# A change to a kernel

A Trainium2 kernel in raw Bass. Each change is traced through the code before it is run; then its result is given, and at the end why.

## The inputs

From the reference program:

~~~python
D_MODEL = 1024
BATCH = 1
SEQ = 512
DEPTH = 2
CHUNK = 64
N_MIXERS = 4
Q_BLOCK = 128
EPS = 1e-6
SUBLN_EPS = 1e-5
NEG = -1e30
N_BUCKETS = 32
MAX_DISTANCE = 128
N_ATT_HEADS = 8
DA_HEADS = N_ATT_HEADS
DA_DIM = D_MODEL // (2 * DA_HEADS)
DA_VDIM = 2 * DA_DIM
CONV_WIDTH = 31
SA_HEADS = N_ATT_HEADS
SA_DIM = D_MODEL // SA_HEADS
SA_LATENT = 256
IDX_HEADS = 8
IDX_DIM = 64
TOPK_MAX = 256
SA_QBLOCK = 64
SA_IN = D_MODEL + SA_LATENT + IDX_HEADS * IDX_DIM + IDX_DIM + IDX_HEADS
SG_CHUNK = 128
SG_WIDTH = 2 * D_MODEL
SG_GROUPS = 8
FFN_DIM = 2816
FFN_CONV = 3
kernel_name = "hybrid_streaming_interleaved_trunk"
~~~

The reference program's inputs, by name, type and shape:

~~~text
x: float32 [1, 512, 1024]
c: float32 [1, 1024]
rel_table: float32 [32, 8]
ada_w: float32 [2, 1024, 6144]
ada_b: float32 [2, 6144]
norm_g: float32 [2, 2, 1024]
final_g: float32 [1024]
da_w_in: float32 [1, 1024, 3072]
da_lam: float32 [1, 4, 64]
da_subln_g: float32 [1, 128]
da_w_out: float32 [1, 1024, 1024]
cv_w_pw1: float32 [1, 1024, 2048]
cv_b_pw1: float32 [1, 2048]
cv_w_dw: float32 [1, 31, 1024]
cv_b_dw: float32 [1, 1024]
cv_ln_g: float32 [1, 1024]
cv_ln_b: float32 [1, 1024]
cv_w_pw2: float32 [1, 1024, 1024]
cv_b_pw2: float32 [1, 1024]
sa_w_in: float32 [0, 1024, 1864]
sa_kv_g: float32 [0, 256]
sa_w_uk: float32 [0, 256, 8, 128]
sa_w_uv: float32 [0, 256, 8, 128]
sa_w_out: float32 [0, 1024, 1024]
sg_w_in: float32 [0, 1024, 4096]
sg_b_in: float32 [0, 4096]
sg_ln_g: float32 [0, 2048]
sg_ln_b: float32 [0, 2048]
sg_w_s: float32 [0, 8, 128, 128]
sg_b_s: float32 [0, 8, 128]
sg_w_out: float32 [0, 2048, 1024]
sg_b_out: float32 [0, 1024]
ff_w_up: float32 [2, 1024, 5632]
ff_w_dw: float32 [2, 3, 5632]
ff_b_dw: float32 [2, 5632]
ff_w_down: float32 [2, 2816, 1024]
~~~

## The kernel

This version passes the check below. Parts that the changes do not touch are left out, as marked.

~~~python
from contextlib import ExitStack
from math import exp
import numpy as np
import concourse.bass as bass
from concourse import mybir
F32 = mybir.dt.float32
F32R = mybir.dt.float32r
ALU = mybir.AluOpType
ACT = mybir.ActivationFunctionType
P = 128
D = 1024
S = 512
DK = D // P
HEADS = 8
HD = D // (2 * HEADS)
QT = S // P
CHUNK = 64
FF = 2816
FM = FF // P
# ... lines 20 to 30 left out
TRI = (0, 1, 3, 6, 10)
PARAMS = {}
PARAM_COLS = 0
for _name, _n in (("c", DK), ("ada_b", 96), ("norm_g", 32), ("final_g", DK), ("subln_g", 1),
                  ("b_pw1", 16), ("b_dw", 8), ("ln_g", 8), ("ln_b", 8), ("b_pw2", 8),
                  ("w_dw", 8 * TAPS), ("ff", 2 * FM * 8)):
    PARAMS[_name] = PARAM_COLS
    PARAM_COLS += _n
class Phase:
    def __init__(self, group, tile, per_group, groups):
        self.group, self.tile, self.per_group, self.groups = group, tile, per_group, groups
        self.bodies = groups // 2
    def chunks(self, j):
        return DOWN_K[j] if self in (DOWN0, DOWN1) else DK
# ... lines 45 to 48 left out
UP0 = OUT.after(2, FM)
DOWN0 = UP0.after(3, DK)
PW1 = DOWN0.after(2, DK)
PW2 = PW1.after(2, DK // 2)
UP1 = PW2.after(2, FM)
DOWN1 = UP1.after(3, DK)
HEAD_FROM_2 = Phase(2, 6, 3, HEADS - 2)
PW1_FROM_2 = Phase(PW1.group + 2, PW1.tile + 4, 2, DK - 2)
LATE0 = 4 + 8 * HEADS
# ... lines 58 to 64 stand in the diff
HI_AT = (0, 2 * DK, 3 * DK, 5 * DK)
POOL_TAPS, PE_TAPS = 7, 5
MORE_PE_TAPS = {6: 2, 7: 5}
def pe_taps_of(t):
    return PE_TAPS + MORE_PE_TAPS.get(t, 0)
PRODS = POOL_TAPS
SHIFT_TILES = 3
class Count:
# ... lines 73 to 81 left out
    def now(self, back=0):
        v = self.start + self.n - back
        return v + self.i * self.step if self.step else v
    def end_loop(self, bodies):
        assert self.n == self.step, (self.n, self.step)
        self.start += bodies * self.step
        self.step, self.i, self.n = 0, 0, 0
def trunk(nc, w_tiles, ada_w, params, x_in, consts, table, lam, scratch, out):
    with ExitStack() as ctx:
        cursor = [(nc.sbuf_base + 63) // 64 * 64]
        def at(name, shape, dtype, offset):
            return nc.alloc_sbuf_tensor_at(name, shape, dtype, offset=offset)
        offset_of = {}
        def sb(name, shape, dtype=F32):
            t = at(name, shape, dtype, cursor[0])
            offset_of[name] = cursor[0]
            cursor[0] += (4 * int(np.prod(shape[1:])) + 63) // 64 * 64
            return t
        def sem(name):
            return ctx.enter_context(nc.semaphore(name))
        x = sb("x", [P, DK, S])
        prm = sb("prm", [P, PARAM_COLS])
        mod = sb("mod", [P, 96])
        gain = sb("gain", [P, 4, DK])
        small = sb("small", [P, 64])
        cact = sb("cact", [P, DK])
# ... lines 108 to 113 stand in the diff
        h_base = cursor[0]
        h_hi = sb("h_hi", [P, DK, S], F32R)
        h_lo = sb("h_lo", [P, DK, S], F32R)
        pad_g = sb("pad_g", [P, S + 2])
        pad_v = sb("pad_v", [P, S + 2])
        tmp0 = sb("tmp0", [P, S])
        tmp1 = sb("tmp1", [P, S])
        rms = sb("rms", [P, S])
# ... lines 122 to 132 stand in the diff
        for n in ("q_hi", "q_lo", "k_hi", "k_lo"):
            qk[n] = sb(n, [P, 2, S], F32R)
        q_hi, q_lo, k_hi, k_lo = (qk[n] for n in ("q_hi", "q_lo", "k_hi", "k_lo"))
        v_t = sb("v_t", [P, S])
        v_hi = sb("v_hi", [P, QT, P], F32R)
        v_lo = sb("v_lo", [P, QT, P], F32R)
        bias = sb("bias", [P, HEADS, S])
# ... lines 140 to 143 left out
        o_base = cursor[0]
        o_t = sb("o_t", [P, HEADS, S])
        assert cursor[0] <= end
        acc = at("acc", [P, S], F32, offset_of["pad_g"])
        o_sq = at("o_sq", [P, S], F32, offset_of["pad_v"])
        tables = at("tables", [P, RELS_PAD + 2 * P], F32, o_base)
# ... lines 150 to 152 left out
        v_even = at("v_even", [P, S], F32, offset_of["v_hi"])
        v_odd = at("v_odd", [P, S], F32, offset_of["v_lo"])
        tab = at("tab", [N_BUCKETS, HEADS], F32, o_at)
        rel_rows = at("rel_rows", [HEADS, RELS_PAD], F32, o_at + 64)
        lam_t = at("lam_t", [P, 4, HD], F32, o_at + 64 + 4 * RELS_PAD)
        lam_p = at("lam_p", [P, 2, HD], F32, o_at + 64 + 4 * RELS_PAD + 16 * HD)
        first_sums = ((acc[:], v_t[:]), (v_even[:], v_odd[:]))
        ada_first = at("ada_first", [P, 4, 2, S], F32, qk_base)
        a_lo_at = offset_of["a_lo"]
# ... lines 162 to 168 stand in the diff
        acc_p = sb("acc_p", [P, 2, S])
        prod = sb("prod", [P, PRODS, S])
        sig = sb("sig", [P, S])
        diag = sb("diag", [P, 2, pe_taps_of(DK - 1), P])
        delta = sb("delta", [P, S])
        rstd = sb("rstd", [P, S])
        dev_sq = sb("dev_sq", [P, DK, S])
        assert cursor[0] <= end
        psum = ctx.enter_context(nc.psum_tensor("psum", [P, 8, S], F32))
        SC, PT, OB = 3, 5, 7
        first_turns = (tmp0[:], tmp1[:], pad_v[:, 2:S + 2])
        WARM = 3
        def turn(n, m):
            return psum[:, 4 + m % 3] if n else first_turns[m % 3]
        ACC_B, ACC_A, TAPS_PE, SHIFT_AT = 4, 5, 6, 7
        SUM_AT, SQ_AT = 0, 1
        DELTA_AT, RSTD_AT, SILU_AT = 4, 5, 6
# ... lines 186 to 191 left out
        ada_late_landed = [sem(f"ada_late_landed{n}") for n in range(4)]
# ... lines 193 to 215 left out
        ada_mm = sem("ada_mm")
        q_done, k_done, sc_done, pt_done = sem("q_done"), sem("k_done"), sem("sc_done"), sem("pt_done")
        o_done, ms_done, ysum_mm, dsq_mm = sem("o_done"), sem("ms_done"), sem("ysum_mm"), sem("dsq_mm")
        dve_step = sem("dve_step")
        dve_setup = sem("dve_setup")
        ada_used = sem("ada_used")
        sq_added = sem("sq_added")
        t_ready, h_ready = sem("t_ready"), sem("h_ready")
        sc_read = sem("sc_read")
# ... lines 225 to 233 left out
        def col(name, n=0):
            if isinstance(n, int):
                return prm[:, PARAMS[name] + n:PARAMS[name] + n + 1]
            return prm[:, bass.ds(n + PARAMS[name], 1)]
        def mcol(n):
            return mod[:, n:n + 1] if isinstance(n, int) else mod[:, bass.ds(n, 1)]
        def tile_of(t, n):
            return t[:, n, :] if isinstance(n, int) else t[:, bass.ds(n, 1), :].rearrange("p o s -> p (o s)")
        def f(t):
            return t.bitcast(F32)
        def lin(i, base, step):
            return base + step * i if isinstance(i, int) else i * step + base
        def piece(t, n):
            return t[n] if isinstance(n, int) else t[bass.ds(n, 1)].rearrange("o p n -> p (o n)")
# ... lines 248 to 252 left out
        def slot_of(ph, i, l):
            pg = ph.per_group
            if ph is OUT and isinstance(i, int) and i == 1 and l < 2:
                return 2 + 3 * l
            return 3 * (l // pg) + l % pg
        def z_of(i, mp):
            w = P * (i + 1)
            at_ = 2 * P * TRI[i] + mp * w
            return z[:, at_:at_ + w]
# ... lines 262 to 265 left out
        def _(sp):
            sp.dma_start(prm[:], params).then_inc(params_in, 16)
            for p in range(4):
                sp.dma_start(ada_first[:, p].rearrange("p k n -> p (k n)"), ada_w[p]).then_inc(ada_first_landed[p], 16)
                sp.dma_start(x[:, 2 * p:2 * p + 2], x_in[:, 2 * p:2 * p + 2]).then_inc(x_landed[p], 16)
                if p == 0:
                    sp.dma_start(tables[:], consts[:, 0:RELS_PAD + 2 * P]).then_inc(consts_in, 16)
            def load_tile(ph, i, l):
                pg = ph.per_group
                if not (isinstance(i, int) and ph.tile + 2 * pg * i + l < 2):
                    sp.wait_ge(lo_done, lin(i, ph.tile + l - 1, 2 * pg))
                words = ph.chunks(l % pg) * P
                buf = (ph.tile + l) % 2
                sp.dma_start(w_raw[:, buf].rearrange("p k n -> p (k n)")[:, 0:words],
                             piece(w_tiles, lin(i, ph.tile + l, 2 * pg))[:, 0:words]).then_inc(raw_landed[buf], 16)
            for p in range(4, 16):
# ... lines 282 to 284 left out
                sp.wait_ge(ada_used, 2 * (p - 3))
                sp.dma_start(ada_first[:, p % 4].rearrange("p k n -> p (k n)"), ada_w[p])\
# ... lines 287 to 289 left out
            def load_ada(it, c, n):
                if not (isinstance(it, int) and it == 0 and c == 0 and n < 2):
                    sp.wait_ge(ada_used, lin(it, 2 * (16 + 4 * c + n - 1), 16))
                sp.dma_start(ada_buf[:, n % 2].rearrange("p k n -> p (k n)"), piece(ada_w, lin(it, 16 + 4 * c + n, 8)))\
                  .then_inc(ada_landed[n % 2], 16)
            with sp.Fori(0, 3) as it:
# ... lines 296 to 301 left out
                for n in range(4):
                    if n < 2:
                        load_tile(OUT, 0, 2 * c + n)
                    load_ada(3, c, n)
            for l in range(4):
                load_tile(OUT, 1, l)
            def load_mid(i, n):
# ... lines 309 to 318 stand in the diff
            with sp.Fori(1, MID + 1) as i:
                for c in range(2):
                    for l in (2 * c, 2 * c + 1):
                        load_tile(UP0, i, l)
                    for n in (2 * c, 2 * c + 1):
                        load_mid(i - 1, n)
            with sp.Fori(MID + 1, UP0.bodies) as i:
                for l in range(4):
                    load_tile(UP0, i, l)
            for l in range(6):
                load_tile(DOWN0, 0, l)
            sp.wait_ge(used, DOWN0.group)
# ... lines 331 to 341 stand in the diff
            for ph in (PW2, UP1, DOWN1):
                with sp.Fori(0, ph.bodies) as i:
                    for l in range(2 * ph.per_group):
                        load_tile(ph, i, l)
            for m in range(DK):
                sp.wait_ge(t_ready, 4 * DK + m + 1)
                sp.dma_start(out[:, m], x[:, m]).then_inc(store, 16)
            sp.wait_ge(store, 16 * DK)
        @block.gpsimd
        def _(pool):
            nc.gpsimd.memset(ones[:], 1.0).then_inc(ones_ready, 1)
# ... lines 353 to 358 left out
            def conv_part(i, c):
# ... lines 360 to 362 left out
                nc.gpsimd.tensor_tensor(acc_p[:, c], prod[:, b % PRODS], prod[:, (b + 1) % PRODS],
                                        ALU.add).then_inc(pool_conv, 2)
                for n in range(2, POOL_TAPS):
                    pool.wait_ge(prod_ready, lin(i, b + n + 1, 2 * POOL_TAPS))
                    pool.wait_ge(pool_conv, lin(i, b + n, 2 * POOL_TAPS))
                    nc.gpsimd.tensor_tensor(acc_p[:, c], acc_p[:, c], prod[:, (b + n) % PRODS],
                                            ALU.add).then_inc(pool_conv, 1)
            def bias_copy(g, par):
                nc.gpsimd.tensor_copy(tmps[par][:], tile_of(bias, g)).then_inc(bias_ready, 1)
# ... lines 372 to 374 left out
            for h in range(HEADS):
                pool.wait_ge(pt_read, 3 + h)
                nc.gpsimd.tensor_tensor(bias[:, h, S - P:S], bias[:, h, S - P:S], mask, ALU.add)\
# ... lines 378 to 382 left out
            with pool.Fori(0, 3) as it:
                for c in range(2):
                    for j in range(3):
                        lo_tile(HEAD_FROM_2, it, 3 * c + j)
                    pool.wait_ge(sc_read, lin(it, SC0 + 8 * (c + 1), 16))
                    bias_copy(lin(it, c + 2, 2), c)
            for i in range(OUT.bodies):
                for l in range(4):
                    lo_tile(OUT, i, l)
            for ph in (UP0, DOWN0):
                with pool.Fori(0, ph.bodies) as i:
# ... lines 394 to 397 left out
            with pool.Fori(0, PW1.bodies - 1) as i:
# ... lines 399 to 402 left out
            for c in range(2):
                for l in (2 * c, 2 * c + 1):
                    lo_tile(PW2, 0, l)
                conv_part(PW1.bodies - 1, c)
# ... lines 407 to 412 left out
            for ph in (UP1, DOWN1):
                with pool.Fori(0, ph.bodies) as i:
# ... lines 415 to 417 left out
        def _(act):
# ... lines 419 to 422 left out
            nc.scalar.activation(cact[:], prm[:, PARAMS["c"]:PARAMS["c"] + DK], ACT.Silu).then_inc(act_setup, 1)
# ... lines 424 to 442 left out
            def load_table(function):
                nc.scalar.activation(sm(TABLE), ones[:, 0:1], function)
# ... lines 445 to 457 left out
            def hi_of_h(n, m):
                act.wait_ge(t_ready, 8 * n + m + 1)
                nc.scalar.activation(h_hi[:, m], turn(n, m), ACT.Identity,
                                     bias=mod[:, SHIFT[n] + m:SHIFT[n] + m + 1]).then_inc(h_hi_ready, 1)
# ... lines 462 to 502 left out
            def attend_act(it, c, splits, next_qk, highs=False):
                def exp_of(i, mp):
                    act.wait_ge(sc_read, lin(it, SC0 + 8 * c + 2 * i + mp + 1, 16))
# ... lines 506 to 553 left out
                nc.scalar.activation(tile_of(o_t, lin(it, c, 2)), psum[:, OB], ACT.Copy).then_inc(o_copied, 1)
# ... lines 555 to 558 left out
                for m in range(EARLY if isinstance(it, int) and c == 0 else 0):
# ... lines 560 to 567 left out
            with act.Fori(0, 3) as it:
# ... lines 569 to 573 left out
            def squares(i, c, base, per_group):
                for j in range(per_group):
# ... lines 576 to 578 left out
                    nc.scalar.activation(tmps[n % 2][:], tile_of(x, lin(i, n, 2 * per_group)),
                                         ACT.Square).then_inc(sq_ready, 1)
            def residual_phase(ph, then, base, per_group):
                if ph.bodies == 2:
# ... lines 583 to 586 left out
                else:
                    with act.Fori(0, ph.bodies - 1) as i:
# ... lines 589 to 591 left out
                for c in range(2):
                    if c:
                        load_table(ACT.Ln)
                    squares(ph.bodies - 1, c, base, per_group)
                    if then and c == 0:
                        split_group(then, 0, 0)
            def up_phase(ph, then, layer):
                def group(i, c, nxt):
                    w = [col("ff", lin(i, 8 * (FM * layer + c) + n, 16)) for n in range(8)]
                    m = lin(i, c, 2)
                    act.wait_ge(used, lin(i, ph.group + c + 1, 2))
                    if not (isinstance(i, int) and i == 0):
                        act.wait_ge(act_ready, lin(i, FM * layer + c - 1, 2))
# ... lines 605 to 610 left out
                    act.wait_ge(conv_g, lin(i, FM * layer + c + 1, 2))
                    nc.scalar.activation(psum[:, 2 * c], taps_g[c], ACT.Silu).then_inc(silu_done, 1)
                    split_tile(nxt[0], nxt[1], nxt[0].per_group * nxt[2] + 1)
                    act.wait_ge(gated, lin(i, FM * layer + c + 1, 2))
                    nc.scalar.activation(tile_of(a_hi, m), psum[:, 2 * c], ACT.Copy).then_inc(a_hi_done, 1)
# ... lines 616 to 620 left out
                with act.Fori(1, ph.bodies - 1) as i:
# ... lines 622 to 624 left out
                for c in range(2):
                    group(ph.bodies - 1, c, (then, 0, c))
            residual_phase(OUT, UP0, 0, 2)
            norm_act(1, UP0)
            up_phase(UP0, DOWN0, 0)
            residual_phase(DOWN0, PW1, DK, 1)
            norm_act(2, PW1)
            def conv_group(i, c, nxt, beside=()):
                act.wait_ge(used, lin(i, PW1.group + c + 1, 2))
                if not (isinstance(i, int) and i == 0 and c == 0):
# ... lines 635 to 638 left out
                if not (isinstance(i, int) and i == 0):
                    act.wait_ge(taps_mm, lin(i, c - 1, 2))
                for n in range(pe_taps_of(2 * i + c) if isinstance(i, int) else PE_TAPS):
# ... lines 642 to 645 left out
                for n in range(POOL_TAPS):
                    b = POOL_TAPS * c + n
                    if not (isinstance(i, int) and i == 0 and b < PRODS):
# ... lines 649 to 661 left out
            with act.Fori(1, PW1.bodies - 1) as i:
# ... lines 663 to 672 left out
            conv_group(PW1.bodies - 1, 0, (PW2, 0, 0))
            for n in range(1, 4):
                dev_square(n)
            conv_group(PW1.bodies - 1, 1, (PW2, 0, 1), [lambda n=n: dev_square(n) for n in range(4, DK - 1)])
# ... lines 677 to 685 left out
            for m in range(DK):
                at_ = psum[:, SILU_AT + m % 2]
# ... lines 688 to 690 left out
                nc.scalar.activation(at_, y[:, m], ACT.Silu, bias=col("ln_b", m)).then_inc(ln_silu, 1)
                act.wait_ge(ln_silu, m + 1)
                nc.scalar.activation(h_hi[:, m], at_, ACT.Copy).then_inc(h_hi_ready, 1)
# ... lines 694 to 696 left out
            residual_phase(DOWN1, None, 3 * DK, 1)
            norm_act(4)
        @block.tensor
        def _(pe):
            def mm3(dst, slot, k, rhs_hi, rhs_lo, first, last):
                nc.tensor.matmul(dst, w_hi[:, slot, k], rhs_hi, start=first, stop=False)
                nc.tensor.matmul(dst, w_hi[:, slot, k], rhs_lo, start=False, stop=False)
# ... lines 704 to 713 stand in the diff
            nc.tensor.matmul(psum[0:HEADS, PT, :], tab[:], onehot[:, 0:S], start=True, stop=True).then_inc(pt_done, 1)
            nc.tensor.matmul(psum[0:HEADS, PT + 1, 0:RELS_PAD - S], tab[:], onehot[:, S:RELS_PAD],
                             start=True, stop=True).then_inc(pt_done, 1)
            def square_sum(n, last):
                first = DK * (n + 1) - last
                pe.wait_ge(sq_added, first)
                nc.tensor.matmul(psum[:, OB], ones[:], rms[:], start=True, stop=False)
                for m in range(DK - last, DK):
                    pe.wait_ge(sq_ready, DK * n + m + 1)
                    nc.tensor.matmul(psum[:, OB], ones[:], tmps[m % 2][:], start=False,
                                     stop=(m == DK - 1)).then_inc(sq_added, 1)
            def keep_warm(n):
                with pe.Fori(0, n):
                    nc.tensor.matmul(psum[:, WARM, 0:P], ones[:], ones[:], start=True, stop=True)
            def first_ada(ch):
                pe.wait_ge(ada_used, 8 * (ch + 1))
                if ch >= 2:
                    pe.wait_ge(sc_read, ch - 1)
                ada_product(SC + ch % 2, *first_sums[ch % 2])
# ... lines 733 to 738 left out
            for m in range(DK):
                pe.wait_ge(sq_ready, m + 1)
                nc.tensor.matmul(psum[:, OB], ones[:], tmps[m % 2][:], start=(m == 0),
# ... lines 742 to 744 left out
            def head_products(it, c, steps, base=0):
# ... lines 746 to 749 left out
                if not (isinstance(it, int) and it == 0 and base + c == 0):
                    pe.wait_ge(qk_lo, lin(it, 2 * (c + base), 4))
                for k in range(DK):
                    if isinstance(it, int) and it == 0 and base + c == 0:
# ... lines 754 to 763 left out
                if not (isinstance(it, int) and it == 0 and base + c == 0):
# ... lines 765 to 771 left out
            def attention_steps(it, c):
                def scores(i):
# ... lines 774 to 776 left out
                    for mp in range(2):
                        pe.wait_ge(sc_read, lin(it, SC0 + 8 * c + 2 * i + mp - 1, 16))
# ... lines 779 to 787 left out
                def turn_v():
                    pe.wait_ge(v_copied, lin(it, c + 1, 2))
                    entry_free(0)
                    for j in range(QT):
                        last = nc.tensor.transpose(psum[:, PT, P * j:P * (j + 1)], v_t[:, P * j:P * (j + 1)], ident[:])
                    last.then_inc(pt_done, 1)
                def turn_p(i):
                    pe.wait_ge(p_ready, lin(it, 4 * c + i + 1, 8))
                    entry_free(1 + i)
                    for j in range(i + 1):
                        last = nc.tensor.transpose(psum[:, PT + (i + 1) % 2, P * j:P * (j + 1)],
                                                   z_of(i, 0)[:, P * j:P * (j + 1)], ident[:])
                    last.then_inc(pt_done, 1)
                def output():
                    pe.wait_ge(pt_read, lin(it, PT0 + 6 * c + 5, 12))
                    pe.wait_ge(ms_read, lin(it, c + 1, 2))
                    for j in range(QT):
# ... lines 805 to 807 left out
                        last = nc.tensor.matmul(dst, v_lo[:, j], pt_hi[:, j, P * j:S], start=False, stop=(j == QT - 1))
                    last.then_inc(o_done, 1)
                def ada():
                    pe.wait_ge(ada_used, lin(it, 8 * (CH0 + c + 1), 16))
                    entry_free(5)
                    ada_product(PT + 1, acc[:])
                def mean_square():
                    pe.wait_ge(o_squared, lin(it, c + 1, 2))
                    nc.tensor.matmul(psum[:, OB], ones[:], o_sq[:], start=True, stop=True).then_inc(ms_done, 1)
# ... lines 817 to 821 left out
            with pe.Fori(0, 3) as it:
# ... lines 823 to 825 left out
            def out_chunk(c, k):
# ... lines 827 to 829 left out
                for j in range(2):
                    last = mm3(psum[:, 2 * c + j], 3 * c + j, k, h_hi[:, k], h_lo[:, k], k == 0, k == DK - 1)
                if k == DK - 1:
                    last.then_inc(used, 1)
# ... lines 834 to 836 left out
            for gap, steps in sorted(attention_steps(3, 1).items()):
                for step in steps if gap != 14 else ():
                    step()
                for c, k in chunks[gap]:
                    if (c, k) == (1, 0):
                        pe.wait_ge(sc_read, SC0 + 8 * HEADS)
# ... lines 843 to 846 left out
            def pair(ph, i, c, ready=None, beside=()):
                weights_ready(ph, i, c, 2)
                for k in range(DK):
                    if ready is not None:
                        pe.wait_ge(h_ready, ready + k + 1)
                    for j in range(2):
                        last = mm3(psum[:, 2 * c + j], slot_of(ph, i, 2 * c + j), k, h_hi[:, k], h_lo[:, k],
# ... lines 854 to 857 left out
                last.then_inc(used, 1)
            def pairs(ph, ready, bank_sem, bank_at, bank_step):
# ... lines 860 to 862 left out
                if ph.bodies == 2:
# ... lines 864 to 867 left out
                with pe.Fori(1, ph.bodies) as i:
# ... lines 869 to 871 left out
            def down(ph, layer):
                def group(i, c):
                    weights_ready(ph, i, c, 3)
                    n = 0
                    for j in range(3):
                        for k in range(DOWN_K[j]):
                            if isinstance(i, int) and i == 0 and c == 0:
                                pe.wait_ge(act_ready, FM * layer + n + 1)
                            last = mm3(psum[:, 2 * c], 3 * c + j, k, a_hi[:, n], a_lo[:, n], n == 0, n == FM - 1)
                            n += 1
                    last.then_inc(used, 1)
                for c in range(2):
                    pe.wait_ge(act_ready, FM * (layer + 1) - 1 + c)
# ... lines 885 to 888 left out
            keep_warm(18)
            def late_ada(total, first, n):
                pe.wait_ge(ada_used, lin(n, 8 * (first + 1), 8))
                pe.wait_ge(sc_read, lin(n, LATE0 + first - MID_CH, 1))
                ada_product(4, total[:])
# ... lines 894 to 898 left out
            with pe.Fori(1, MID + 1) as i:
                up0_pair(i, 0)
                late_ada(acc_mid, MID_CH, i - 1)
                up0_pair(i, 1)
            with pe.Fori(MID + 1, UP0.bodies) as i:
                for c in range(2):
                    up0_pair(i, c)
            group = down(DOWN0, 0)
            with pe.Fori(1, DOWN0.bodies) as i:
# ... lines 908 to 918 stand in the diff
                if t:
                    pe.wait_ge(y_ready, t + 2)
                for n in range(pe_taps_of(t)):
                    tap = POOL_TAPS + n
                    last = nc.tensor.matmul(psum[:, TAPS_PE], diag[:, t % 2, n], u_pad[:, t % 2, tap:tap + S],
                                            start=(n == 0), stop=(n == pe_taps_of(t) - 1))
                last.then_inc(taps_mm, 1)
            def shift_sum(m):
                pe.wait_ge(y_ready, m + 3)
                last = nc.tensor.matmul(psum[:, SHIFT_AT], ones[:], y[:, m], start=(m == 0),
                                        stop=(m == SHIFT_TILES - 1))
                if m == SHIFT_TILES - 1:
                    last.then_inc(ysum_mm, 1)
            def dev_sums(n):
# ... lines 933 to 937 left out
                if m >= SHIFT_TILES:
                    last = nc.tensor.matmul(psum[:, SUM_AT], ones[:], y[:, m], start=(n == 0), stop=(n == DK - 1))
                if n == DK - 1:
                    last.then_inc(ysum_mm, 1)
                pe.wait_ge(devsq_ready, n + 1)
                pe.wait_ge(shift_ready, 1)
                nc.tensor.matmul(psum[:, SQ_AT], ones[:], dev_sq[:, n], start=(n == 0),
                                 stop=(n == DK - 1)).then_inc(dsq_mm, 1)
            for t in range(DK):
# ... lines 947 to 952 stand in the diff
            pe.wait_ge(u_ready, DK - 1)
            for n in range(4):
                dev_sums(n)
            pe_taps(DK - 1)
            for n in range(4, DK):
                dev_sums(n)
            keep_warm(24)
            pairs(PW2, 4 * DK, x_done, 2 * DK, 2)
            square_sum(3, 2)
            keep_warm(18)
            pairs(UP1, 5 * DK, act_ready, FM, 1)
            group = down(DOWN1, 1)
            with pe.Fori(1, DOWN1.bodies) as i:
# ... lines 966 to 970 left out
        def _(dve):
# ... lines 972 to 975 left out
            def lambda_sums():
# ... lines 977 to 979 left out
                dve.wait_ge(dve_step, own.now())
                V.reduce_sum(sm(LSUM, 2), lam_p[:], mybir.AxisListType.X).then_inc(dve_setup, 1)
                V.tensor_scalar(sm(SUB_G), col("subln_g"), 1.0 - LAMBDA_INIT, None, ALU.mult).then_inc(o_normed, 1)
            def add_squares(n, buf):
                dve.wait_ge(sq_ready, n)
                V.tensor_tensor(rms[:], rms[:], tmps[buf][:], ALU.add).then_inc(sq_added, 1)
            dve.wait_ge(dve_step, own.now())
            def ada_part(buf, k, total, first_at):
                scalar = cact[:, k:k + 1]
                if k == 0:
                    V.tensor_scalar(total, buf, scalar, None, ALU.mult).then_inc(ada_used, 1)
                else:
                    dve.wait_ge(ada_used, first_at)
                    V.scalar_tensor_tensor(out=total, in0=buf, scalar=scalar, in1=total,
                                           op0=ALU.mult, op1=ALU.add).then_inc(ada_used, 1)
            def first_chunk(ch):
                for n in range(4):
                    p = 4 * ch + n
                    dve.wait_ge(ada_first_landed[p % 4], 16 * (p // 4 + 1))
                    for kk in range(2):
                        k, total = 2 * n + kk, first_sums[ch % 2][kk]
                        if k == 0 and ch >= 2:
                            dve.wait_ge(ada_mm, ch - 1)
                        if n == 0:
                            V.tensor_scalar(total, ada_first[:, p % 4, kk], cact[:, k:k + 1], None, ALU.mult)\
                             .then_inc(ada_used, 1)
                        else:
                            dve.wait_ge(ada_used, 2 * p + kk - 1)
                            V.scalar_tensor_tensor(out=total, in0=ada_first[:, p % 4, kk], scalar=cact[:, k:k + 1],
                                                   in1=total, op0=ALU.mult, op1=ALU.add).then_inc(ada_used, 1)
            def first_out(ch):
                to = FIRST_AT[ch]
                dve.wait_ge(ada_mm, ch + 1)
                V.tensor_tensor(mod[:, to:to + 4], psum[:, SC + ch % 2, 0:4],
                                prm[:, PARAMS["ada_b"] + to:PARAMS["ada_b"] + to + 4], ALU.add).then_inc(sc_read, 1)
            def gain_of(n, lo, hi):
                s, g = SHIFT[n] + DK, PARAMS["norm_g"] + DK * n
                V.tensor_scalar(gain[:, n, lo:hi], mod[:, s + lo:s + hi], 1.0, None, ALU.add)\
                 .then_inc(dve_step, own.tick())
                dve.wait_ge(dve_step, own.now())
                V.tensor_tensor(gain[:, n, lo:hi], gain[:, n, lo:hi], prm[:, g + lo:g + hi], ALU.mult)\
                 .then_inc(dve_step, own.tick())
                dve.wait_ge(dve_step, own.now())
            def norm_tiles(n, lo, hi):
                for m in range(lo, hi + 1):
                    if m < hi:
                        if m >= 3:
                            dve.wait_ge(h_ready, HI_AT[n] + m - 2)
                        V.scalar_tensor_tensor(out=turn(n, m), in0=x[:, m], scalar=gain[:, n, m:m + 1],
# ... lines 1029 to 1034 stand in the diff
                                               in1=f(h_hi[:, m - 1]), op0=ALU.add, op1=ALU.subtract)\
                         .then_inc(h_ready, 1)
            dve.wait_ge(act_setup, 1)
            first_chunk(0)
            lambda_sums()
            first_chunk(1)
            first_chunk(2)
            first_out(0)
            first_out(1)
            dve.wait_ge(sc_read, 2)
# ... lines 1045 to 1050 left out
            dve.wait_ge(sc_read, 4)
# ... lines 1052 to 1055 left out
            dve.wait_ge(dve_step, own.now())
            V.tensor_scalar(sm(NEG_LAM), sm(NEG_LAM), -LAMBDA_INIT, None, ALU.add).then_inc(dve_step, own.tick())
            def norm(n):
                if n < 4:
                    gain_of(n, 0, DK)
                dve.wait_ge(rms_ready, n + 1)
                if n < 4:
                    norm_tiles(n, 0, DK)
                    return
                for m in range(DK):
                    V.scalar_tensor_tensor(out=x[:, m], in0=x[:, m], scalar=col("final_g", m),
                                           in1=psum[:, OB], op0=ALU.mult, op1=ALU.mult).then_inc(t_ready, 1)
# ... lines 1068 to 1074 left out
            def logits(it, c, i):
# ... lines 1076 to 1079 left out
                for mp in range(2):
                    w = P * (i + 1)
                    V.tensor_tensor_reduce(z_of(i, mp), psum[:, SC + mp, 0:w],
                                           tmps[c % 2][:, S - w:S], -1.0, HUGE, ALU.add, ALU.min,
                                           sm(NM + 2 * i + mp)).then_inc(sc_read, 1)
# ... lines 1085 to 1087 left out
            def attend(it, c, next_qk, lows=False):
                def mix(i):
                    dve.wait_ge(exps, lin(it, 8 * c + 2 * i + 2, 16))
                    V.reciprocal(sm(RS + 2 * i, 2), sm(SM + 2 * i, 2)).then_inc(dve_step, own.tick())
                    dve.wait_ge(dve_step, own.now())
# ... lines 1093 to 1095 left out
                    dve.wait_ge(dve_step, own.now())
                    V.scalar_tensor_tensor(out=z_of(i, 0), in0=z_of(i, 0), scalar=sm(RS + 2 * i), in1=e1,
                                           op0=ALU.mult, op1=ALU.add).then_inc(p_ready, 1)
# ... lines 1099 to 1104 left out
                def ada(n):
                    dve.wait_ge(ada_landed[n % 2], lin(it, 16 * (2 * c + n // 2 + 1), 64))
                    for kk in range(2):
                        ada_part(ada_buf[:, n % 2, kk], 2 * n + kk, acc[:],
                                 lin(it, 8 * (CH0 + c) + 2 * n + kk, 16))
# ... lines 1110 to 1138 left out
                def rest_of_ada():
                    ada(3)
                    dve.wait_ge(ada_mm, lin(it, CH0 + c + 1, 2))
                    ch4 = lin(it, 4 * (CH0 + c), 8)
                    to = mod[:, ch4:ch4 + 4] if isinstance(it, int) else mod[:, bass.ds(ch4, 4)]
                    b4 = lin(it, PARAMS["ada_b"] + 4 * (CH0 + c), 8)
                    ab = prm[:, b4:b4 + 4] if isinstance(it, int) else prm[:, bass.ds(b4, 4)]
                    V.tensor_tensor(to, psum[:, PT + 1, 0:4], ab, ALU.add).then_inc(pt_read, 1)
# ... lines 1147 to 1150 left out
                for m in range(EARLY if isinstance(it, int) and c == 0 else 0):
# ... lines 1152 to 1154 left out
                o_g = tile_of(o_t, lin(it, c, 2))
# ... lines 1156 to 1162 left out
            with dve.Fori(0, 3) as it:
# ... lines 1164 to 1169 left out
            def clear_sum(n):
                dve.wait_ge(t_ready, DK * n)
                V.memset(rms[:], 0.0).then_inc(dve_step, own.tick())
                dve.wait_ge(dve_step, own.now())
# ... lines 1174 to 1178 left out
            def residual(i, c, ph, base, per_group, gate, last=False):
                dve.wait_ge(used, lin(i, ph.group + c + 1, 2))
                for j in range(per_group):
                    n = per_group * c + j
                    xt = tile_of(x, lin(i, n, 2 * per_group))
                    V.scalar_tensor_tensor(out=xt, in0=psum[:, 2 * c + j], scalar=mcol(lin(i, gate + n, 2 * per_group)),
                                           in1=xt, op0=ALU.mult, op1=ALU.add).then_inc(x_done, 1)
                if not last:
                    add_group(i, c, base, per_group)
            def ada_piece(buf, total, n, first_at):
                for kk in range(2):
                    ada_part(buf[:, kk], 2 * n + kk, total[:], first_at + (2 * n + kk))
            def mid_pieces(i, c):
# ... lines 1192 to 1204 stand in the diff
                    g, v = taps_g[c], taps_v[c]
                    dve.wait_ge(pad_ready, lin(i, 2 * (FM * layer + c) + 1, 4))
                    V.scalar_tensor_tensor(out=g[:, 1:S], in0=psum[:, 2 * c, 0:S - 1], scalar=w[1], in1=g[:, 1:S],
                                           op0=ALU.mult, op1=ALU.add).then_inc(dve_step, own.tick())
                    dve.wait_ge(pad_ready, lin(i, 2 * (FM * layer + c) + 2, 4))
                    V.scalar_tensor_tensor(out=v[:, 1:S], in0=psum[:, 2 * c + 1, 0:S - 1], scalar=w[5],
                                           in1=v[:, 1:S], op0=ALU.mult, op1=ALU.add).then_inc(dve_step, own.tick())
                    dve.wait_ge(dve_step, own.now(back=1))
                    V.scalar_tensor_tensor(out=g[:, 2:S], in0=psum[:, 2 * c, 0:S - 2], scalar=w[0], in1=g[:, 2:S],
                                           op0=ALU.mult, op1=ALU.add).then_inc(conv_g, 1)
                    dve.wait_ge(dve_step, own.now())
                    V.scalar_tensor_tensor(out=v[:, 2:S], in0=psum[:, 2 * c + 1, 0:S - 2], scalar=w[4],
                                           in1=v[:, 2:S], op0=ALU.mult, op1=ALU.add).then_inc(taps_done, 1)
                    dve.wait_ge(silu_done, lin(i, FM * layer + c + 1, 2))
                    dve.wait_ge(taps_done, lin(i, FM * layer + c + 1, 2))
                    V.tensor_tensor(psum[:, 2 * c], psum[:, 2 * c], v, ALU.mult).then_inc(gated, 1)
                    dve.wait_ge(a_hi_done, lin(i, FM * layer + c + 1, 2))
                    m = lin(i, c, 2)
                    V.tensor_tensor(tile_of(a_lo, m), psum[:, 2 * c], f(tile_of(a_hi, m)), ALU.subtract)\
                     .then_inc(act_ready, 1)
                if layer == 0:
                    group(0, 0)
                    mid_pieces(0, 0)
                    group(0, 1)
                    mid_pieces(0, 1)
                    own.loop(4)
# ... lines 1231 to 1243 stand in the diff
                with dve.Fori(first, FM // 2) as i:
                    own.body(i - first)
                    for c in range(2):
                        group(i, c)
                own.end_loop(FM // 2 - first)
            clear_sum(1)
            for i in range(OUT.bodies):
                for c in range(2):
                    residual(i, c, OUT, 0, 2, GATE[0], last=2 * i + c == 3)
# ... lines 1253 to 1274 stand in the diff
                V.memset(u_pad[:, c, 0:TAPS - 1], 0.0).then_inc(y_ready, 1)
            dve.wait_ge(y_ready, 2)
            def first_merge(t):
                dve.wait_ge(pool_conv, POOL_TAPS * (t + 1))
                dve.wait_ge(dve_step, own.now())
                V.tensor_tensor(y[:, t], psum[:, ACC_A], acc_p[:, t % 2], ALU.add).then_inc(dve_step, own.tick())
            def second_merge(t, back):
                dve.wait_ge(dve_step, own.now(back=back))
                V.tensor_tensor(y[:, t], psum[:, ACC_B], y[:, t], ALU.add).then_inc(dve_step, own.tick())
            def last_merge(t, back):
                dve.wait_ge(taps_mm, t + 1)
                dve.wait_ge(dve_step, own.now(back=back))
                V.tensor_tensor(y[:, t], psum[:, TAPS_PE], y[:, t], ALU.add).then_inc(y_ready, 1)
            def conv(t):
# ... lines 1289 to 1291 left out
                V.scalar_tensor_tensor(out=u_pad[:, c, TAPS - 1:], in0=psum[:, 2 * c], scalar=col("b_pw1", t),
                                       in1=sig[:], op0=ALU.add, op1=ALU.mult).then_inc(u_ready, 1)
# ... lines 1294 to 1297 left out
                if t:
                    dve.wait_ge(dve_step, own.now(back=1))
# ... lines 1300 to 1314 left out
                for n in range(TAPS - 3, POOL_TAPS + pe_taps_of(t) - 1, -1):
                    total = psum[:, ACC_A if n % 2 == 0 else ACC_B]
                    dve.wait_ge(dve_step, own.now(back=1))
                    V.scalar_tensor_tensor(out=total, in0=u_pad[:, c, n:n + S], scalar=w[n], in1=total,
                                           op0=ALU.mult, op1=ALU.add).then_inc(dve_step, own.tick())
# ... lines 1320 to 1335 left out
            dve.wait_ge(dve_step, own.now())
# ... lines 1337 to 1342 left out
            dve.wait_ge(dve_step, own.now())
# ... lines 1344 to 1354 left out
            for i in range(PW2.bodies):
                for c in range(2):
                    residual(i, c, PW2, 2 * DK, 2, GATE[2], last=2 * i + c == 3)
            norm(3)
            up(1)
            clear_sum(4)
            with dve.Fori(0, DOWN1.bodies - 1) as i:
                for c in range(2):
                    residual(i, c, DOWN1, 3 * DK, 1, GATE[3])
            for c in range(2):
                residual(DOWN1.bodies - 1, c, DOWN1, 3 * DK, 1, GATE[3], last=c == 1)
            norm(4)
# ... lines 1367 to 1380 left out
def kernel(**inputs):
# ... lines 1382 to 1390 left out
    def down_tiles(w):
        t = np.zeros((DK, 3, P, D), np.float32)
        whole = tiles(w, list(range(DK)))
        at = 0
        for j, k in enumerate(DOWN_K):
            t[:, j, :, 0:k * P] = whole[:, :, at:at + k * P]
            at += k * P
        return t.reshape(3 * DK, P, D)
    pairs = lambda n: [m + n * j for m in range(n) for j in range(2)]
    w_tiles = np.concatenate([
        tiles(a["da_w_in"][0], [m + HEADS * j for m in range(HEADS) for j in range(3)]),
        tiles(a["da_w_out"][0], list(range(DK))),
        tiles(a["ff_w_up"][0], pairs(FM)), down_tiles(a["ff_w_down"][0]),
        tiles(a["cv_w_pw1"][0], pairs(DK)), tiles(a["cv_w_pw2"][0], list(range(DK))),
        tiles(a["ff_w_up"][1], pairs(FM)), down_tiles(a["ff_w_down"][1])])
    ada = a["ada_w"].reshape(2, 4, 2, P, 12, S).transpose(0, 4, 1, 3, 2, 5).reshape(24, 4, P, 2 * S)
    ada = ada[[n // 4 for n in FIRST_AT] + list(range(4, 24))].reshape(96, P, 2 * S)
    dw, b = a["ff_w_dw"].reshape(2, 3, 2, FM, P), a["ff_b_dw"].reshape(2, 1, 2, FM, P)
    ff = np.concatenate([dw, b], axis=1).transpose(4, 0, 3, 2, 1)
    w_dw = a["cv_w_dw"][0].reshape(TAPS, DK, P).transpose(2, 1, 0)
    params = np.concatenate([columns(a[n]) if n != "w_dw" else w_dw.reshape(P, -1) for n in (
        "c", "ada_b", "norm_g", "final_g", "da_subln_g", "cv_b_pw1", "cv_b_dw", "cv_ln_g", "cv_ln_b",
        "cv_b_pw2", "w_dw")] + [ff.reshape(P, -1)], axis=1)
    assert params.shape == (P, PARAM_COLS)
    arrays = {
        "w_tiles": w_tiles, "ada_w": ada, "params": params,
# ... lines 1417 to 1426 left out
~~~

## The check

Each version is built for the chip and then run in the instruction-level simulator with its race detector on. The run must end, and the outputs must be finite and agree with the reference within bounds. A version can fail by a data race, a semaphore race, a deadlock, NaN or inf, wrong values, a read of memory that it has not written, or a refusal by the build. The simulator fills memory that was never written with NaN and refuses most reads of bytes that still belong to an earlier tile. The race detector takes semaphore waits and drains, with what follows from them, as order. Queue order serves between TensorE's matmuls and transposes, except in the row-tile case below; on another engine it does not order a compute instruction's write after an earlier compute instruction's read, whatever the distance. It also counts as data races, when nothing orders them, two engines on one PSUM bank and 32-partition quadrant, reads included; two matmuls from different row tiles of one tiling mode into one bank and quadrant; and two Pool instructions in which different Q7 cores both read or both write the same 16 partitions, the cores being counted from each operand's start partition. A wait on an engine's compute instruction covers its earlier compute instructions. Most reads of SBUF or PSUM bytes last written under another tensor's name are refused, padding included.

## Change 1, to the kernel above

~~~diff
--- before.py
+++ after.py
@@ -58,7 +58,8 @@
 SQ_ORDER = (4, 5, 0, 1, 2, 3, 6, 7)
 EARLY = 4
 FIRST_AT = (0, DK, DK // 2, DK + DK // 2)
-MID = 8
+MID = 4
+LATE = 8
 MID_CH, LATE_CH = 12, 12 + MID
 SHIFT = (0, 24, 48, 72)
 GATE = (16, 40, 64, 88)
@@ -108,6 +109,10 @@
         gated_bias = sb("gated_bias", [P, DK])
         ident = sb("ident", [P, P])
         ones = sb("ones", [P, P])
+        big = cursor[0]
+        a_hi = sb("a_hi", [P, FM, S], F32R)
+        a_lo = sb("a_lo", [P, FM, S], F32R)
+        end = cursor[0]
         w_raw = sb("w_raw", [P, 2, DK, P])
         w_hi = sb("w_hi", [P, 6, DK, P], F32R)
         w_lo = sb("w_lo", [P, 6, DK, P], F32R)
@@ -122,11 +127,7 @@
         tmps = (tmp0, tmp1)
         taps_g = (tmp0[:], pad_g[:, 2:S + 2])
         taps_v = (tmp1[:], pad_v[:, 2:S + 2])
-        big = cursor[0]
-        a_hi = sb("a_hi", [P, FM, S], F32R)
-        a_lo = sb("a_lo", [P, FM, S], F32R)
         assert cursor[0] <= nc.sbuf_usable_end, (cursor[0], nc.sbuf_usable_end)
-        end = cursor[0]
         cursor[0] = big
         qk = {}
         qk_base = cursor[0]
@@ -162,7 +163,7 @@
         ada_mid = at("ada_mid", [P, 2, 2, S], F32, a_lo_at + 4 * S * 2 * MID)
         acc_mid = at("acc_mid", [P, S], F32, a_lo_at + 4 * S * (2 * MID + 4))
         ada_late = at("ada_late", [P, 4, 2, S], F32, h_base)
-        acc_late = at("acc_late", [P, S], F32, h_base + 4 * 2 * S * 4)
+        acc_late = at("acc_late", [P, LATE, S], F32, h_base + 4 * 2 * S * 4)
         cursor[0] = big
         u_pad = sb("u_pad", [P, 2, TAPS - 1 + S])
         y = sb("y", [P, DK, S])
@@ -309,10 +310,10 @@
                 sp.wait_ge(ada_used, lin(i, 2 * (4 * MID_CH + n - 1), 8))
                 sp.dma_start(ada_mid[:, n % 2].rearrange("p k n -> p (k n)"), piece(ada_w, lin(i, 4 * MID_CH + n, 4)))\
                   .then_inc(ada_mid_landed[n % 2], 16)
-            def load_late(i, n):
-                sp.wait_ge(ada_used, lin(i, 2 * (4 * LATE_CH + n - 3), 8))
-                sp.dma_start(ada_late[:, n].rearrange("p k n -> p (k n)"), piece(ada_w, lin(i, 4 * LATE_CH + n, 4)))\
-                  .then_inc(ada_late_landed[n], 16)
+            def load_late(i, q):
+                sp.wait_ge(ada_used, lin(i, 2 * (4 * LATE_CH + q - 3), 16))
+                sp.dma_start(ada_late[:, q % 4].rearrange("p k n -> p (k n)"), piece(ada_w, lin(i, 4 * LATE_CH + q, 8)))\
+                  .then_inc(ada_late_landed[q % 4], 16)
             for l in range(4):
                 load_tile(UP0, 0, l)
             sp.wait_ge(h_ready, 2 * DK)
@@ -331,11 +332,12 @@
             with sp.Fori(1, DOWN0.bodies) as i:
                 for l in range(6):
                     load_tile(DOWN0, i, l)
-                    if l < 4:
-                        load_late(i - 1, l)
+                    for q in ((0, 1), (2,), (3,), (4, 5), (6,), (7,))[l]:
+                        load_late(i - 1, q)
             for l in range(4):
                 load_tile(PW1, 0, l)
-                load_late(DOWN0.bodies - 1, l)
+                for q in (2 * l, 2 * l + 1):
+                    load_late(DOWN0.bodies - 1, q)
             with sp.Fori(1, PW1.bodies) as i:
                 for l in range(4):
                     load_tile(PW1, i, l)
@@ -704,10 +706,10 @@
                 return nc.tensor.matmul(dst, w_lo[:, slot, k], rhs_hi, start=False, stop=last)
             def weights_ready(ph, i, c, tiles):
                 pe.wait_ge(lo_done, lin(i, ph.tile + ph.per_group * c + tiles, 2 * ph.per_group))
-            def ada_product(bank, *totals):
-                for j in range(4):
+            def ada_product(bank, *totals, at_=0):
+                for j in range(at_, at_ + 4):
                     for n, total in enumerate(totals):
-                        last = nc.tensor.matmul(psum[:, bank, j:j + 1], total[:, P * j:P * (j + 1)], ones[:, 0:1],
+                        last = nc.tensor.matmul(psum[:, bank, j:j + 1], total[:, P * (j - at_):P * (j - at_ + 1)], ones[:, 0:1],
                                                 start=(n == 0), stop=(n == len(totals) - 1))
                 last.then_inc(ada_mm, 1)
             pe.wait_ge(consts_in, 64)
@@ -908,11 +910,13 @@
                 for c in range(2):
                     pe.wait_ge(x_done, lin(i, DK + c - 1, 2))
                     group(i, c)
-                    if c == 0:
-                        late_ada(acc_late, LATE_CH, i - 1)
-            late_ada(acc_late, LATE_CH, DOWN0.bodies - 1)
+            def last_ada(q):
+                pe.wait_ge(ada_used, 8 * (LATE_CH + q + 1))
+                ada_product(WARM, acc_late[:, q], at_=4 * q)
+            last_ada(0)
             square_sum(2, 1)
-            keep_warm(18)
+            for q in range(1, LATE):
+                last_ada(q)
             def pe_taps(t):
                 pe.wait_ge(diag_ready, sum(pe_taps_of(n) for n in range(t + 1)))
                 pe.wait_ge(u_ready, t + 1)
@@ -947,6 +951,8 @@
                 beside = [lambda t=t: pe_taps(t - 1)] if t else []
                 if 2 <= t < 2 + SHIFT_TILES:
                     beside.append(lambda t=t: shift_sum(t - 2))
+                if t == 1:
+                    pe.wait_ge(sc_read, LATE0 + MID + 1)
                 if t >= 2:
                     pe.wait_ge(u_ready, t - 1)
                 pair(PW1, t // 2, t % 2, 3 * DK if t < 2 else None, beside)
@@ -1029,6 +1035,8 @@
                                                in1=psum[:, OB] if n else rms[:],
                                                op0=ALU.mult, op1=ALU.mult).then_inc(t_ready, 1)
                     if m > lo:
+                        if n == 2:
+                            dve.wait_ge(ada_mm, LATE_CH + m)
                         dve.wait_ge(h_hi_ready, HI_AT[n] + m)
                         V.scalar_tensor_tensor(out=h_lo[:, m - 1], in0=turn(n, m - 1),
                                                scalar=mod[:, SHIFT[n] + m - 1:SHIFT[n] + m],
@@ -1192,13 +1200,19 @@
                 for n in (2 * c, 2 * c + 1):
                     dve.wait_ge(ada_mid_landed[n % 2], lin(i, 16 * (c + 1), 32))
                     ada_piece(ada_mid[:, n % 2], acc_mid, n, lin(i, 8 * MID_CH, 8))
-            def late_out(first, n):
-                dve.wait_ge(ada_mm, lin(n, first + 1, 1))
-                c4 = lin(n, 4 * first, 4)
+            def mid_out(n):
+                dve.wait_ge(ada_mm, lin(n, MID_CH + 1, 1))
+                c4 = lin(n, 4 * MID_CH, 4)
                 to = mod[:, c4:c4 + 4] if isinstance(n, int) else mod[:, bass.ds(c4, 4)]
-                b4 = lin(n, PARAMS["ada_b"] + 4 * first, 4)
+                b4 = lin(n, PARAMS["ada_b"] + 4 * MID_CH, 4)
                 ab = prm[:, b4:b4 + 4] if isinstance(n, int) else prm[:, bass.ds(b4, 4)]
                 V.tensor_tensor(to, psum[:, 4, 0:4], ab, ALU.add).then_inc(sc_read, 1)
+            def late_out():
+                dve.wait_ge(ada_mm, LATE_CH + LATE)
+                first, b = 4 * LATE_CH, PARAMS["ada_b"] + 4 * LATE_CH
+                V.tensor_tensor(mod[:, first:first + 4 * LATE], psum[:, WARM, 0:4 * LATE], prm[:, b:b + 4 * LATE],
+                                ALU.add).then_inc(sc_read, 1)
+                dve.wait_ge(sc_read, LATE0 + MID + 1)
             def up(layer):
                 def group(i, c):
                     w = [col("ff", lin(i, 8 * (FM * layer + c) + n, 16)) for n in range(8)]
@@ -1231,13 +1245,13 @@
                     with dve.Fori(1, MID) as i:
                         own.body(i - 1)
                         group(i, 0)
-                        late_out(MID_CH, i - 1)
+                        mid_out(i - 1)
                         mid_pieces(i, 0)
                         group(i, 1)
                         mid_pieces(i, 1)
                     own.end_loop(MID - 1)
                     group(MID, 0)
-                    late_out(MID_CH, MID - 1)
+                    mid_out(MID - 1)
                     group(MID, 1)
                 first = MID + 1 if layer == 0 else 0
                 own.loop(4)
@@ -1253,22 +1267,25 @@
             norm(1)
             up(0)
             clear_sum(2)
-            def down0(i, first):
-                residual(i, 0, DOWN0, DK, 1, GATE[1])
-                if not first:
-                    late_out(LATE_CH, i - 1)
-                for n in range(4):
-                    dve.wait_ge(ada_late_landed[n], lin(i, 16, 16))
-                    ada_piece(ada_late[:, n], acc_late, n, lin(i, 8 * LATE_CH, 8))
-                residual(i, 1, DOWN0, DK, 1, GATE[1], last=isinstance(i, int) and i == DOWN0.bodies - 1)
-            down0(0, True)
-            with dve.Fori(1, DOWN0.bodies - 1) as i:
-                down0(i, False)
-            down0(DOWN0.bodies - 1, False)
-            late_out(LATE_CH, DOWN0.bodies - 1)
+            def late_pieces(i, c):
+                for q in range(4 * c, 4 * c + 4):
+                    dve.wait_ge(ada_late_landed[q % 4], lin(i, 16 * (c + 1), 32))
+                    for kk in range(2):
+                        k = 2 * (q % 4) + kk
+                        ada_part(ada_late[:, q % 4, kk], k, tile_of(acc_late, lin(i, c, 2)),
+                                 lin(i, 8 * (LATE_CH + c) + k, 16))
+            def down0(i):
+                for c in range(2):
+                    late_pieces(i, c)
+                    residual(i, c, DOWN0, DK, 1, GATE[1], last=isinstance(i, int) and i == DOWN0.bodies - 1 and c == 1)
+            with dve.Fori(0, DOWN0.bodies - 1) as i:
+                down0(i)
+            down0(DOWN0.bodies - 1)
+            norm(2)
+            late_out()
             V.tensor_tensor(gated_bias[:], mod[:, GATE[2]:GATE[2] + DK],
                             prm[:, PARAMS["b_pw2"]:PARAMS["b_pw2"] + DK], ALU.mult).then_inc(dve_step, own.tick())
-            norm(2)
+            dve.wait_ge(dve_step, own.now())
             for m in range(DK):
                 V.tensor_scalar(x[:, m], x[:, m], gated_bias[:, m:m + 1], None, ALU.add).then_inc(dve_step, own.tick())
             for c in range(2):
~~~

### Trace

1. Inventory, in diff order.
- MID goes 8→4, LATE=8 is new, so MID_CH=12 and LATE_CH=16.
- a_hi/a_lo, `big` and `end` move ahead of w_raw.
- acc_late becomes [P,8,S].
- SP: load_late takes q in 0..7 with slot q%4, interleaved with the DOWN0 and PW1 tile loads.
- PE: `at_` is added to ada_product. last_ada writes bank WARM=3. One keep_warm(18) goes. A sc_read wait is added at t==1.
- DVE: an ada_mm wait in norm_tiles for n==2; mid_out and late_out; late_pieces before each residual; norm(2) before late_out and gated_bias, with a new dve_step wait.

2. Is every modulation chunk still made once? The first phase gives chunks 0..3 and the heads 4..11. Mid gives 12..15, columns 48..63. Late gives 16..23, columns 64..95. Norm 2 needs shift 48..55 and gain 56..63, both from mid. GATE[2]=64, norm 3 and GATE[3] are late. The SP index `lin(i, 4 * LATE_CH + q, 8)` runs 64..71 for i=0 and 88..95 for i=3. All 96 pieces are covered.

3. Space. a_hi is 22·2048=45056 bytes and so is a_lo, so the region from `big` to `end` is still 90112 bytes, and both inner asserts use the moved `end`. The sum of sb() sizes is unchanged. ada_late is 16384 bytes at h_base, exactly h_hi. acc_late is 8·2048=16384 at h_base+16384, exactly h_lo. Lines 140-143 and 150-152 are left out; printed aliases start inside the region.

4. Mid buffers. ada_mid now sits on a_lo tiles 8..11 and acc_mid on tile 12. Does a_lo overwrite them early? Bodies 0..3 write tiles 0..7. group(4,0) writes tile 8, which is ada_mid[:,0,0], last read by piece n=2 of mid_pieces(3,1). Piece n=3 then waits `dve.wait_ge(ada_used, first_at)` beyond that read. Tiles 10 and 11 come in body 5, after mid_out(3), whose ada_mm wait follows PE's ada_used wait. Tile 12 comes in body 6, also after it. Before UP0 these bytes hold attention data, but SP passes `sp.wait_ge(h_ready, 2 * DK)` before load_mid, after attention's `h_lo` writes.

5. Mid counts. sc_read is 4+64=68=LATE0 after attention. late_ada(n) waits 68+n, and mid_out raises it to 72. DVE: pieces 0, then bodies 1..3, then mid_out(3) between the groups of body 4. PE runs bodies 1..4 with products 0..3. own: loop(4) with end_loop(3), four ticks per body; then Fori(5,11) with end_loop(6). These agree.

6. Late loads. Piece p=64+8i+q reuses the slot of p-4, so it needs ada_used≥2(p-3); the code gives 122+2q+16i. At i=0,q=4 that is 130, piece 64 fully used. Each slot lands twice per body: `16 * (c + 1)` plus 32i gives 16, 32, then 48 at i=1 and 128 at i=3,c=1. The second DMA is issued only after DVE has consumed the first, so two DMAs never share a slot semaphore in flight. ada_part waits 128+8c+k+16i, exactly the count before it.

7. First overwrite of h_hi/h_lo. SP has `sp.wait_ge(used, DOWN0.group)`, so all UP0 matmuls are over before the first DMA into ada_late. DVE writes acc_late only after that DMA has landed, so acc_late follows PE's h_lo reads too. That closes even though late_pieces(0,0) now precedes residual(0,0).

8. Deadlock, since residual now waits on late data. SP body 1: l=0 and l=1 need only DOWN0 body 0's lo tiles. l=2 needs tile 6's lo, hence group 0's `used`; group 0 does not depend on the late pieces. q=4..6 need pieces 0..2 used. l=5 needs tile 9's lo and group 1; by the printed formula group g waits x_done≥8+g-1 from body 1 on, while group 1, in body 0, waits for act_ready and no x_done. (Body 0's own `group` call is left out.) Middle trip, i=2: l=2 needs group 2 and x_done 9, l=5 group 3 and x_done 10, both residuals whose pieces are already loaded. Last: PW1 l=2 needs group 6 used, with x_done 13, reached by residual(2,0) before body 3's pieces. q=6,7 follow at l=3. No cycle.

9. PE tail. last_ada(0) waits ada_used≥136, long met. last_ada(7) waits 192, the final count. Bank 3 was last used by UP0; DOWN0's first group waits act_ready to FM, so its readers are done. DOWN0 itself uses banks 0 and 2, square_sum bank 7, norm(2) turns banks 4..6. Columns 4q..4q+3 are each a single start-and-stop matmul, with `total[:, P * (j - at_)...]` in range. The Trainium skill's PSUM page says `first_mm` clears bits over the bank, not data, so earlier columns keep their values.

10. h_lo over acc_late. For m=1 DVE waits ada_mm≥17, so last_ada(0) has read acc_late[:,0] before h_lo[:,0] is written. For m=4 it waits 20; for m=8, 24. PE reaches these without h_ready: square_sum(2,1) needs ACT squares, then last_ada(1..7). rms_ready depends on square_sum only. DVE's own accumulations are ordered through PE's ada_used wait. ACT writes h_hi after `act.wait_ge(t_ready, 8 * n + m + 1)`, and that DVE increment comes after all ada_late reads.

11. Could PW1 hit bank 3 while late_out reads it? t=0 writes banks 0 and 1. At t==1 PE waits `LATE0 + MID + 1`=73; mid left 72 and late_out adds one. late_out follows norm(2) and waits ada_mm 24, already issued. Neither a collision nor a circular wait.

12. Reordered norm(2). gain_of reads mod 56..63 from mid_out. DVE's `used` waits for DOWN0 follow PE's act_ready waits, increments later than mid_out, so that same-engine read is ordered. Bank 4's mid_out read before the turn writes closes through the same chain. late_out waits its own sc_read before gated_bias reads mod, and `dve.wait_ge(dve_step, own.now())` covers gated_bias before x uses it. The x writes follow norm's x reads through h_hi_ready 24. Operands are at most one PSUM tensor each. Tick totals are unchanged.

13. Weighing. No fault is met. The riskiest new access is h_lo written over acc_late, closed by `dve.wait_ge(ada_mm, LATE_CH + m)`; next is bank 3, closed by the sc_read wait at t==1. What remains uncertain is in unprinted aliases and ACT lines. The forecast is that the version passes.

Verdict before the run: it passes the check (chance of passing: 87 in 100).

### Result

The version deadlocked.

~~~text
DeadlockException: Deadlock detected!
simulate(): machine quiescent with 6 timeline(s) still parked — deadlock:
  Core 0: DVE waits for SP, SP waits for PL, PL waits for ACT, ACT waits for DVE.
  The program has branches, so an instruction said to be still to come may never run.
  Core 0: DVE is stuck at I-7021 (RegisterAlu, just before kernel.py:999): ada_late_landed3 (Sem119) is 0 and must be >= 16. SP I-560 (DMACopy, kernel.py:315) would add 16, but comes 4 instructions after I-7955, where SP is stuck; 3 more instructions would add to it.
  Core 0: SP is stuck at I-7955 (FusedRegOps, just before kernel.py:280): lo_done (Sem126) is 82 and must be >= 83. PL I-1005 (TensorTensor, kernel.py:359) adds 1 on each pass of its loop, and PL is stuck in that loop at I-1005; 31 more instructions would add to it.
  Core 0: PL is stuck at I-1005 (TensorTensor, kernel.py:359): hi_done (Sem129) is 82 and must be >= 83. ACT I-1929 (Activation, kernel.py:431) would add 1, but comes 5 instructions after I-1908, where ACT is stuck; 49 more instructions would add to it.
  Core 0: ACT is stuck at I-1908 (RegisterAlu, just before kernel.py:581): x_done (Sem175) is 8 and must be >= 9. DVE I-7033 (TensorScalarPtr, kernel.py:1192) would add 1, but comes 6 instructions after I-7021, where DVE is stuck; 15 more instructions would add to it.
  Core 0: PE is stuck at I-8076 (FusedRegOps, just before kernel.py:704): x_done (Sem175) is 8 and must be >= 9. DVE I-7033 (TensorScalarPtr, kernel.py:1192) would add 1, but comes 6 instructions after I-7021, where DVE is stuck; 15 more instructions would add to it.
~~~

## Trying a fix

DVE waits in `late_pieces(0, 0)` for `ada_late_landed3` at 16, the load q=3. SP stands before it, in DOWN0 body 1 at l=2: `lo_done` must reach 76+6+2-1=83, tile 82's low half. Pool lacks that tile's `hi_done`. ACT stands in `squares` at `x_done` 9, likely before the split of tile 82; `residual(0, 0)` would supply 9, but the change put it behind pieces 0..3. The tuple `((0, 1), (2,), (3,), (4, 5), (6,), (7,))` closes the circle. Likewise l=5 needs tile l=3's low half, behind `residual(i, 1)` and pieces 4..7, yet q=7 follows it. A repair must issue q=0..3 before l=2 and q=4..7 before l=5. Moving the loads keeps DVE's order. The PW1 list already issues q=3 before l=2.

~~~diff
--- before.py
+++ after.py
@@ -333,5 +333,5 @@
                 for l in range(6):
                     load_tile(DOWN0, i, l)
-                    for q in ((0, 1), (2,), (3,), (4, 5), (6,), (7,))[l]:
+                    for q in ((0, 1), (2, 3), (), (4, 5), (6, 7), ())[l]:
                         load_late(i - 1, q)
             for l in range(4):
~~~

Before l=2, SP now waits only for the previous body's pieces 4..7, and before l=5 only for this body's pieces 0..3. Those are already issued, so both residuals can release ACT's splits. Piece order, slots, counts and space stay as they were. The last body ends in the PW1 list, where l=2 follows q=3 and l=3 needs only the first split group. The remaining risk is a later fault, in the PW1 handover or a left-out alias, that the deadlock hid. Chance of passing: 86 in 100.

The patched version passed the check.

The run confirms that the deadlock is gone; the patched version was not run on a chip. The patch cures the fault. It gives up the change's placing of q=3 behind l=2 and q=7 behind l=5. By the code, putting `residual` ahead of `late_pieces` again would also break the circle; that order was not run. So "A repair must issue" is too strong: moving the loads is one repair. Moving q=7 was not tested alone. "SP now waits only for the previous body's pieces 4..7" is false: `load_tile` also waits for `lo_done`, and in body 1 the pieces before q=0..3 are mid's. "before l=5 only for this body's pieces 0..3" is false for the same `lo_done` waits. The try also rests on left-out lines: ACT's loop in `residual_phase` (lines 589 to 591) is not printed, and its order is taken from the printed tail and the message.

## Why change 1 failed

An engine's queue runs in order, so a load that a wait depends on must not stand behind a load that this wait holds up. Before the change `residual(i, 0, DOWN0, ...)` stood ahead of the late pieces, which protected the l=2 load. A chip would hang too: these are real semaphore waits, and the Trainium skill's page on debugging hangs names unsatisfiable waits as a cause.

The trace in hindsight. Step 8 went wrong: "l=2 needs tile 6's lo, hence group 0's `used`; group 0 does not depend on the late pieces." It followed the weight slot to PE but left out ACT, which makes the high part before Pool can make the low one. The printed tail of `residual_phase` runs `squares(...)` before `split_group(then, 0, 0)`, and `squares` reads x, so it must follow the residual. Asking which ACT work precedes the split would have found the missing wait.

The rest of step 8 has the same gap. Its x_done 9 and 10 for i=2, and 13 for PW1's l=2 are only PE's waits, and for l=5 in body 1 it counts no residual at all. With ACT's squares ahead of each split, as that tail shows and the message bears out for body 1, these loads need 10, 11 and 12, and 15. "No cycle" and step 13's "No fault is met" are therefore false.

Step 12's "h_hi_ready 24" is also wrong: HI_AT[2] is 3·8 = 24, and m=8 waits for 32. Its conclusion there stands. Step 3's "printed aliases start inside the region" is too wide: `acc`, `o_sq`, `ada_late` and `acc_late` start at `pad_g`, `pad_v` and in h_hi and h_lo, outside `big` to `end`. No fault follows from it.

To carry over. When work that waits for a DMA is moved ahead of a residual, trace each load that the issuing queue places before that DMA through every engine preparing its buffer. Include the in-order work on each engine that itself waits for the residual.
